# A change to a kernel

A Trainium2 kernel in raw Bass for eight cores. Each change is traced through the code before it is run; then its result is given, and at the end why.

## The inputs

From the reference program:

~~~python
D_MODEL = 1024
BATCH = 1
SEQ = 2048
DEPTH = 1
GRID_W = 64
CTX_LEN = 256
N_HEADS = 8
HEAD_DIM = 64
D_ATTN = N_HEADS * HEAD_DIM
D_HYENA = 512
HYENA_ORDER = 2
FILTER_HIDDEN = 64
POS_BANDS = 16
POS_FEATS = 1 + 2 * POS_BANDS
DECAY_TARGET = 1e-2
DECAY_FAST_PCT = 0.3
DECAY_SLOW_PCT = 1.5
D_FF = 2816
CONV_WIDTH = 3
WIN_ROWS = 8
WIN_COLS = 16
ROPE_BASE = 10000.0
RMS_EPS = 1e-6
N_BRANCHES = 2
N_MOD = 6
D_IN = 3 * D_ATTN + (HYENA_ORDER + 1) * D_HYENA + N_BRANCHES * D_MODEL
kernel_name = 'hybrid_na_hyena_convffn_dit_block'
~~~

The reference program's inputs, by name, type and shape, before any split over the cores:

~~~text
x: float32 [1, 2048, 1024]
c: float32 [1, 1024]
ctx: float32 [1, 256, 1024]
c_ctx: float32 [1024]
w_mod: float32 [1, 1024, 6144]
b_mod: float32 [1, 6144]
norm_mix_pre: float32 [1, 1024]
norm_mix_post: float32 [1, 1024]
norm_ffn_pre: float32 [1, 1024]
norm_ffn_post: float32 [1, 1024]
w_in: float32 [1, 1024, 5120]
b_in: float32 [1, 5120]
na_rpb: float32 [1, 8, 15, 31]
hy_conv_w: float32 [1, 3, 1536]
hy_conv_b: float32 [1, 1536]
hy_filt_w1: float32 [1, 33, 64]
hy_filt_b1: float32 [1, 64]
hy_filt_w2: float32 [1, 64, 64]
hy_filt_b2: float32 [1, 64]
hy_filt_w3: float32 [1, 64, 1024]
hy_filt_b3: float32 [1, 1024]
hy_sin_freq: float32 [1, 2, 64]
hy_decay: float32 [1, 2, 512]
hy_skip: float32 [1, 512]
w_o_na: float32 [1, 512, 1024]
w_o_hy: float32 [1, 512, 1024]
w_out: float32 [1, 1024, 1024]
ffn_w_up: float32 [1, 1024, 5632]
ffn_conv_w: float32 [1, 3, 5632]
ffn_conv_b: float32 [1, 5632]
ffn_w_down: float32 [1, 2816, 1024]
~~~

## The kernel

This version passes the check below. Parts that the changes do not touch are left out, as marked.

~~~python
from contextlib import ExitStack
import concourse.bass as bass
import numpy as np
from concourse import mybir
F32 = mybir.dt.float32
F32R = mybir.dt.float32r
ALU = mybir.AluOpType
ACT = mybir.ActivationFunctionType
AX = mybir.AxisListType
ds = bass.ds
P = 128
BANK = 512
CORES = 8
D_MODEL, SEQ, CTX = 1024, 2048, 256
KD = D_MODEL // P
# ... lines 16 to 18 left out
KH = D_HYENA // P
# ... lines 20 to 22 left out
RMS_EPS = 1e-6
MASKED = -1e30
OWN = SEQ // CORES
LOCAL = OWN + 2
# ... lines 27 to 37 left out
Q0, K0, V0, U0, X00, GATE0, IN_CHUNKS = 0, 4, 8, 12, 20, 24, 40
MOD_CHUNKS = 48
SH_MIX, SC_MIX, G_MIX, SH_FFN, SC_FFN, G_FFN = (KD * i for i in range(6))
BLK = OWN
NFFT = 2 * BLK
# ... lines 43 to 49 stand in the diff
_at = 0
for _name, _n in (("b_in", 40), ("b_mod", 48), ("mix_pre", 8), ("mix_post", 8), ("ffn_pre", 8), ("ffn_post", 8),
                  ("hy_w0", 12), ("hy_w1", 12), ("hy_w2", 12), ("hy_b", 12), ("skip", 4),
                  ("ff_w0", 44), ("ff_w1", 44), ("ff_w2", 44), ("ff_b", 44)):
    VEC[_name] = _at
    _at += _n
N_VEC = _at
EDGE, OWN_BLK, SIDE, SIGN = 0, 2, 2 + BLOCKS, 2 + 3 * BLOCKS
N_COREC = SIGN + 2
class Core:
# ... lines 60 to 66 stand in the diff
        return ctx.enter_context(nc.sbuf_tensor(f"{tag}_{name}", shape, dt))
    def ps(name, shape):
        return ctx.enter_context(nc.psum_tensor(f"{tag}_{name}", shape, F32))
    def sem(name):
        s = ctx.enter_context(nc.semaphore(f"{tag}_{name}"))
        sems.append(s)
        return s
    sb.tag = tag
# ... lines 75 to 88 left out
def setup_phase(nc, core):
    d = core.d
    with ExitStack() as ctx:
        sb, ps, sem, sems = scope(nc, ctx, "setup")
        const_in = sem("const_in")
        with nc.Block() as block:
            @block.sync
            def _(sp):
                sp.dma_start(core.vec[:, :], d["vec"]).then_inc(const_in, 16)
                sp.dma_start(core.corec[:, :], d["corec"]).then_inc(const_in, 16)
                sp.dma_start(core.mean[:, :], d["mean"]).then_inc(const_in, 16)
# ... lines 100 to 106 stand in the diff
    magic = float(1.5 * 2 ** 23)
    pi_below = 3.1415925
    N_T = SEQ // P
    CHAIN = 7
# ... lines 111 to 117 stand in the diff
        w3 = sb("w3", [P, 2 * D_HYENA])
        sines = sb("sines", [P, 2, half])
        hid = sb("hid", [P, 4])
        decay = sb("decay", [P, 2, D_HYENA])
        neg_t = sb("neg_t", [P, 2, N_T])
        drop = sb("drop", [P, 2, N_T])
# ... lines 124 to 126 left out
        wm = sb("wm", [P, WM, KD // 2, BANK])
        mod_row = sb("mod_row", [2, MOD1 * P])
        dec = sb("dec", [P, 4, D_HYENA])
        kc = sb("kc", [P, 2, 2, D_HYENA])
        kabs = sb("kabs", [P, KABS, D_HYENA])
# ... lines 132 to 140 stand in the diff
        ps_n = ps("ps_n", [P, BANK])
        x_in = [sem(f"x_in{h}") for h in range(2)]
        xl_in = [sem(f"xl_in{b}") for b in range(XL)]
        wm_in = [sem(f"wm_in{m}") for m in range(WM)]
        kc_stored = [sem(f"kc_stored{b}") for b in range(2)]
        x_sq, x_used, xl_sq, xl_used, ms_done, eps_added, rooted, rs_done = (
            sem(n) for n in ("x_sq", "x_used", "xl_sq", "xl_used", "ms_done", "eps_added", "rooted", "rs_done"))
        z_in, const_in, next_x = sem("z_in"), sem("const_in"), sem("next_x")
        ready, mm_layer, layer, wrap = (sem(n) for n in ("ready", "mm_layer", "layer", "wrap"))
        silu, wm_used, mod_mm, mod_out, mod_flip, mod_done = (sem(n) for n in ("silu", "wm_used", "mod_mm", "mod_out", "mod_flip", "mod_done"))
# ... lines 151 to 162 stand in the diff
        @block.sync
        def _(sp):
# ... lines 165 to 171 left out
            def load_mod(n):
                if n >= WM:
                    sp.wait_ge(wm_used, n - WM + 1)
# ... lines 175 to 193 left out
            sp.dma_start(core.ident[:, :], d["ident"]).then_inc(const_in, 16)
            for n in range(WM, 2 * GROUPS):
                load_mod(n)
            load_tokens(0)
            for k in range(KD):
                load_local(k)
# ... lines 200 to 207 stand in the diff
            sp.wait_ge(next_x, 16 * FIRST)
        @block.gpsimd
        def _(pool):
# ... lines 211 to 213 left out
            pool.memset(core.rs[:, :], 1.0).then_inc(ready, 1)
            pool.memset(ksum[:, :], 0.0).then_inc(ksum_done, 1)
            for n in range(2 * N_T):
                pool.wait_ge(kabs_done, n + 1)
                pool.wait_ge(ksum_done, n + 1)
                nc.gpsimd.tensor_tensor(ksum[:, :], ksum[:, :], kabs[:, n % KABS, :], ALU.add).then_inc(ksum_done, 1)
                k = SUMS.get(n - 1, 0)
# ... lines 221 to 227 stand in the diff
                if g >= 2:
                    pe.wait_ge(mod_out, g - 1)
                for h in range(2):
                    n = 2 * g + h
                    pe.wait_ge(wm_in[n % WM], 16 * (n // WM) + 16)
                    for k in range(KD // 2):
                        last = nc.tensor.matmul(ps_s[0:2, g % 2, :], core.cond[:, KD // 2 * h + k, :], wm[:, n % WM, k, :],
                                                start=(h == 0 and k == 0), stop=(h == 1 and k == KD // 2 - 1))
                    last.then_inc(wm_used, 1)
                pe.wait_ge(wm_used, 2 * g + 2)
                pe.sem_inc(mod_mm, 1)
# ... lines 239 to 244 left out
            def tile(n):
                t, s = divmod(n, 2)
                if t % (N_T // 2) == 0:
                    c = t // (N_T // 2)
                    if s == 0:
                        pe.wait_ge(layer, 3 + c)
                    else:
                        pe.wait_ge(moved[c], 16)
# ... lines 253 to 259 left out
            pe.wait_ge(silu, 1)
            for c in range(2):
# ... lines 262 to 269 stand in the diff
                    last = nc.tensor.matmul(ps_n[row:row + 32, 0:n], core.mean[:, 0:32], xl[:, k % XL, ds(lo, n)], start=(k == 0), stop=(k == KD - 1))
                last.then_inc(xl_used, 1)
            pe.wait_ge(layer, 4)
# ... lines 273 to 286 stand in the diff
                    for m in range(PER):
                        last = nc.tensor.matmul(mean_square[:, m:m + 1], xsum[:, ds(P * m, P)], core.mean[:, 0:1], start=True, stop=True)
                    last.then_inc(ms_done, 1)
            pe.wait_ge(ksum_done, 2 * N_T + 1)
            pe.wait_ge(eps_added, 2)
# ... lines 292 to 295 left out
        def _(act):
            def square(k):
                if k % (KD // 2) == 0:
                    act.wait_ge(x_in[k // (KD // 2)], 16)
# ... lines 300 to 308 stand in the diff
            def modulation(g):
                act.wait_ge(mod_mm, g + 1)
                nc.scalar.activation(mod_row[:, ds(BANK * g, BANK)], ps_s[0:2, g % 2, :], ACT.Copy).then_inc(mod_out, 1)
            act.wait_ge(z_in, 16 * N_Z)
            nc.scalar.activation(core.cond[:, :, :], cond[:, :, :], ACT.Silu).then_inc(silu, 1)
            def sine(n, c):
                act.wait_ge(wrap, CHAIN * (2 * n + c + 1))
                at = ds(quarter * c, quarter)
                if n == 0:
                    nc.scalar.activation(h1[:, at], turns[:, at], ACT.Sin).then_inc(layer, 1)
                    return
                nc.scalar.activation(h1[64:, at], turns[64:, at], ACT.Sin).then_inc(turned, 1)
                nc.scalar.activation(sines[0:64, 0, at], turns[0:64, at], ACT.Sin).then_inc(layer, 1)
                act.wait_ge(turned, c + 1)
                act.dma_start(sines[0:64, 1, at], h1[64:, at]).then_inc(moved[c], 16)
            sine(0, 0)
            modulation(0)
            sine(0, 1)
            modulation(1)
            act.wait_ge(const_in, 16 * N_CONST)
# ... lines 329 to 335 stand in the diff
                if n >= 4:
                    act.wait_ge(kc_done, n - 3)
                nc.scalar.activation(dec[:, n % 4, :], decay[:, s, :], ACT.Exp, bias=drop[:, s, t:t + 1], scale=neg_t[:, s, t:t + 1]).then_inc(dec_done, 1)
            def magnitudes(n):
                act.wait_ge(kc_done, n + 1)
                if n >= KABS:
                    act.wait_ge(ksum_done, n - KABS + 2)
                nc.scalar.activation(kabs[:, n % KABS, :], kc[:, n // 2 % 2, n % 2, :], ACT.Abs).then_inc(kabs_done, 1)
            def store(t):
                if t < 2:
                    for s in range(2):
                        act.wait_ge(kc_done, 2 * t + s + 1)
                        act.dma_start(d["kc"][BLOCKS * (1 - s), t], kc[:, t % 2, s, :]).then_inc(kc_stored[t % 2], 16)
# ... lines 349 to 353 left out
            for n in range(2 * N_T + LAG):
                if n < 2 * N_T:
                    decays(n)
                if n >= 5 and n % 2 == 1:
# ... lines 358 to 373 stand in the diff
            act.wait_ge(next_stored, 16)
        @block.vector
        def _(dve):
            done = [0]
            def chain(ins):
# ... lines 379 to 385 stand in the diff
                    at = ds(quarter * c, quarter)
                    y, w = h2[:, at], turns[:, at]
                    dve.wait_ge(mm_layer, 2 * n + c + 1)
                    if n:
                        dve.wait_ge(layer, c + 1)
# ... lines 391 to 397 left out
            for t in range(N_T):
                r, b = t // 2, t % 2
                for s in range(2):
                    n = 2 * t + s
                    if n == FLIP_AT + 2:
                        dve.wait_ge(mod_flip, 1)
# ... lines 404 to 409 stand in the diff
                    if t in (2, 3):
# ... lines 411 to 420 left out
                dve.wait_ge(part, t if t > 2 else 2)
# ... lines 422 to 438 stand in the diff
    d, vec, u, x_group = core.d, core.vec, core.u, core.x_group
# ... lines 440 to 459 stand in the diff
        block_ctx = ExitStack()
        block = block_ctx.enter_context(nc.Block())
        jobs = [(g, c) for g in range(GROUPS) for c in range(CHUNKS)]
# ... lines 463 to 473 left out
        def target(g, c, lo, hi):
            q, second = divmod(c, 2)
# ... lines 476 to 483 stand in the diff
                    sp.dma_start(x_group[:, g % 2, k, :], d["x"][k][:, ds(BANK * g, BANK)]).then_inc(x_in[g - 2][k], 16)
        @block.gpsimd
        def _(pool):
# ... lines 487 to 494 stand in the diff
                    pool.wait_ge(x_used, KD * (g - 1) + k)
                    nc.gpsimd.tensor_tensor(xsum[:, :], xsum[:, :], sq[:, k % 2, :], ALU.add).then_inc(x_used, 1)
# ... lines 497 to 504 stand in the diff
                pe.wait_ge(x_used, KD * g)
                for m in range(PER):
                    last = nc.tensor.matmul(ms[:, PER * g + m:PER * g + m + 1], xsum[:, ds(P * m, P)], core.mean[:, 0:1], start=True, stop=True)
                last.then_inc(ms_done, 1)
# ... lines 509 to 512 left out
            pe.wait_ge(ones_set, 1)
# ... lines 514 to 543 left out
        def _(act):
            def high(g, k):
# ... lines 546 to 548 left out
                nc.scalar.activation(act_hi[:, slot(g, k), :], x_group[:, g % 2, k, :], ACT.Identity, bias=col[:, 1, k:k + 1]).then_inc(act_hi_done, 1)
            def square(g, k):
                if g >= 2:
                    act.wait_ge(x_in[g - 2][k], 16)
                if k == 0:
                    if g >= 2:
                        act.wait_ge(ms_done, g - 1)
                    nc.scalar.activation(xsum[:, :], x_group[:, g % 2, k, :], ACT.Square).then_inc(x_used, 1)
                    return
                if k >= 3:
                    act.wait_ge(x_used, KD * (g - 1) + k - 1)
                elif g >= 2:
# ... lines 561 to 577 stand in the diff
                nc.scalar.activation(target(g, c, 0, BANK), acc[:, j % BANKS, :], ACT.Identity, bias=const[:, 0, c:c + 1],
                                     scale=vec[:, VEC["hy_w2"] + c:VEC["hy_w2"] + c + 1]).then_inc(centre, 1)
# ... lines 580 to 586 stand in the diff
                    nc.scalar.activation(rs[:, g + 1, :], rs[:, g + 1, :], ACT.Sqrt).then_inc(rooted, 1)
                if c == SPREAD_AT:
                    for k in range(KD):
# ... lines 590 to 599 stand in the diff
                for m in range(PER):
                    nc.vector.tensor_scalar(diag[:, ds(P * m, P)], core.ident[:, :], src[:, m:m + 1], None, ALU.mult).then_inc(diag_done, 1)
            def scale(g, k):
                t = x_group[:, g % 2, k, :]
                nc.vector.scalar_tensor_tensor(t, t, col[:, 0, k:k + 1], rs_all[:, :], ALU.mult, ALU.mult).then_inc(scaled, 1)
            def low(g, k):
                dve.wait_ge(act_hi_done, KD * g + k + 1)
                nc.vector.scalar_tensor_tensor(act_lo[:, slot(g, k), :], x_group[:, g % 2, k, :], col[:, 1, k:k + 1],
                                               act_hi[:, slot(g, k), :].bitcast(F32), ALU.add, ALU.subtract).then_inc(act_lo_done, 1)
# ... lines 609 to 615 stand in the diff
                    else:
                        dve.wait_ge(own_step, last_of[q])
# ... lines 618 to 647 stand in the diff
                steps[0] += 1
            def conv(j):
                g, c = jobs[j]
                q, second = divmod(c, 2)
# ... lines 652 to 655 left out
                after(stt(o[:, 1:], x[:, 0:BANK - 1], taps("hy_w1", c), o[:, 1:], ALU.mult, ALU.add))
                if g:
                    old = carry[:, (g - 1) % 2, c, :]
                    after(stt(o[:, 0:1], old[:, 1:2], taps("hy_w1", c), o[:, 0:1], ALU.mult, ALU.add))
                dve.wait_ge(conv_step, steps[0])
                if g:
                    after(stt(o[:, 0:2], old, taps("hy_w0", c), o[:, 0:2], ALU.mult, ALU.add))
                else:
                    after(tt(o[:, 1:2], o[:, 1:2], const[:, 1, c:c + 1], ALU.subtract))
                if g == GROUPS - 1:
                    end, new = target(g, c, BANK, BANK + 1), carry[:, g % 2, c, :]
                    after(nc.vector.tensor_scalar(end, new[:, 1:2], taps("hy_w1", c), const[:, 3, c:c + 1], ALU.mult, ALU.add))
                    dve.wait_ge(conv_step, steps[0])
                    after(stt(end, new[:, 0:1], taps("hy_w0", c), end, ALU.mult, ALU.add))
                stt(o[:, 2:], x[:, 0:BANK - 2], taps("hy_w0", c), o[:, 2:], ALU.mult, ALU.add).then_inc(conv_done, 1)
                if second:
                    width = BANK + (1 if g == GROUPS - 1 else 0)
                    mine = u[:, q, ds(BANK * g, width)]
# ... lines 674 to 685 stand in the diff
                    dve.wait_ge(ms_done, g + 1)
                    nc.vector.tensor_scalar(rs[:, g + 1, :], ms[:, ds(PER * (g + 1), PER)], RMS_EPS, None, ALU.add).then_inc(eps_added, 1)
                    dve.wait_ge(rooted, g + 1)
                    nc.vector.reciprocal(rs[:, g + 1, :], rs[:, g + 1, :]).then_inc(rs_done, 1)
                    dve.wait_ge(rs_done, g + 1)
                    diagonal(g + 1, rs[:, g + 1, :])
                if g < GROUPS - 1 and c == SPREAD_AT:
                    dve.wait_ge(spread, g + 2)
                    for k in range(KD):
# ... lines 695 to 701 stand in the diff
def hyena_phase(nc, core):
    d, vec, u = core.d, core.vec, core.u
# ... lines 704 to 708 left out
    with ExitStack() as ctx:
        sb, ps, sem, sems = scope(nc, ctx, "hy")
# ... lines 711 to 723 left out
        u_own = core.u_own
        x_own, w_own = sb("x_own", [P, KD, NQ]), sb("w_own", [P, WQ, KD, P])
        pick, col = sb("pick", [P, 2, P]), sb("col", [P, 3, KD])
# ... lines 727 to 732 left out
            sem(n) for n in ("flipped", "ut_done", "spec_mm", "even_out", "spec_done", "k_step", "prods", "pool_prods", "summed"))
# ... lines 734 to 739 stand in the diff
        block_ctx = ExitStack()
        block = block_ctx.enter_context(nc.Block())
        flat = lambda t: t.rearrange("p f c -> p (f c)")
        work = [("half", 0)] + [w for i in range(1, HALVES) for w in (("half", i), ("block", BLOCKS - i))]
        made = {w: n + 1 for n, w in enumerate(work)}
# ... lines 745 to 879 left out
        def _(dve):
            sign, minus = core.corec[:, SIGN:SIGN + 1], core.corec[:, SIGN + 1:SIGN + 2]
            re, im = slice(0, 2), slice(2, 4)
            tt = nc.vector.tensor_tensor
            def spectrum(n, dst):
# ... lines 885 to 887 left out
                tt(dst[:, 0:FT:2, :], even[:, n % 2, :, :], odd, ALU.add).then_inc(spec_done, 1)
                tt(dst[:, 1:FT:2, :], even[:, n % 2, :, :], odd, ALU.subtract).then_inc(spec_done, 1)
            nc.vector.tensor_scalar(col[:, 2, :], core.mod[:, SC_MIX:SC_MIX + KD, 0], 1.0, None, ALU.add).then_inc(cols, 1)
# ... lines 891 to 896 stand in the diff
            for k in range(KD):
                nc.vector.scalar_tensor_tensor(x_own[:, k, :], x_own[:, k, :], col[:, 0, k:k + 1], own[:, QB - 1, 0:NQ], ALU.mult, ALU.mult
                                               ).then_inc(own_scaled, 1)
            spectrum(0, spec_d[:, 0, :, :])
            for i in range(1, HALVES):
# ... lines 902 to 916 left out
                for n, a, b in ((0, re, re), (2, re, im), (3, im, re)) + (((1, im, im),) if i % 2 else ()):
                    tt(prod[:, i % 2, n, :], flat(us[:, a, :]), flat(ks[:, b, :]), ALU.mult).then_inc(prods, 1)
            y_im = flat(total[:, im, :])
            dve.wait_ge(prods, by_vector(BLOCKS))
            dve.wait_ge(summed, 4 * (BLOCKS - 1))
            for n in range(2):
                if n:
                    dve.wait_ge(last_summed, 1)
                tt(y_im, y_im, prod[:, BLOCKS % 2, 2 + n, :], ALU.add).then_inc(last_summed, 1)
            dve.wait_ge(ends_in, 32 * BLOCKS)
            tt(ends[:, 0, :], ends[:, 0, :], ends[:, 1, :], ALU.add).then_inc(corr_step, 1)
# ... lines 928 to 933 stand in the diff
                dve.wait_ge(scaled, q + 1)
                dve.wait_ge(inv_mm, q + 1)
                nc.vector.scalar_tensor_tensor(core.y_hy[:, q, :], sums[:, q // 2, q % 2, 0:LOCAL], core.rnorm[:, q:q + 1], u_own[:, q, :],
# ... lines 937 to 939 left out
        def _(pool):
            re, im = slice(0, 2), slice(2, 4)
            y_re, y_im = flat(total[:, re, :]), flat(total[:, im, :])
            tt = nc.gpsimd.tensor_tensor
# ... lines 944 to 970 left out
class Ring:
    def __init__(self, nc, sb, sem, slots, before=0):
        self.nc, self.slots, self.before = nc, slots, before
# ... lines 974 to 979 left out
        self.hi_done, self.ready, self.used = sem("w_hi_done"), sem("w_ready"), sem("w_used")
    def load(self, sp, c, src, used=None):
        if c >= self.slots:
            sp.wait_ge(self.used, c - self.slots + 1 if used is None else used)
        sp.dma_start(self.raw[:, c % self.slots, :, :], src).then_inc(self.come[c % self.slots], 16)
    def split_hi(self, act, c, there=None):
        slot = c % self.slots
        if there is None:
            act.wait_ge(self.come[slot], 16 * ((c - self.before) // self.slots) + 16)
        self.nc.scalar.activation(self.hi[:, slot, :, :], self.raw[:, slot, :, :] if there is None else there, ACT.Copy).then_inc(self.hi_done, 1)
    def split_lo(self, pool, c, there=None):
        slot = c % self.slots
        pool.wait_ge(self.hi_done, c + 1)
        self.nc.gpsimd.tensor_tensor(self.lo[:, slot, :, :], self.raw[:, slot, :, :] if there is None else there,
                                     self.hi[:, slot, :, :].bitcast(F32), ALU.subtract).then_inc(self.ready, 1)
def local_phase(nc, core):
    d, vec, mod, corec = core.d, core.vec, core.mod, core.corec
    NQ = REACH
    BANKS = 6
    WM = 5
    MOD1, MOD2 = G_MIX, MOD_CHUNKS
    GROUPS = (MOD2 - MOD1) * P // BANK
    PER = BANK // P
    with ExitStack() as ctx:
        sb, ps, sem, sems = scope(nc, ctx, "loc")
        ring = Ring(nc, sb, sem, 4)
# ... lines 1006 to 1015 left out
        col = sb("col", [P, 2, 3, KD])
# ... lines 1017 to 1028 left out
        ones_set, mod_step, mod_mm, mod_done = (sem(n) for n in ("ones_set", "mod_step", "mod_mm", "mod_done"))
        part_in = [sem(f"part_in{b}") for b in range(2)]
        qp_in = sem("qp_in")
        cols, spread, rs_copied, scaled, act_hi_done, act_lo_done = (
            sem(n) for n in ("cols", "spread", "rs_copied", "scaled", "act_hi_done", "act_lo_done"))
# ... lines 1034 to 1037 left out
        banks, before, user, at_bank = [], [], {}, 0
# ... lines 1039 to 1062 left out
        def _(sp):
            sp.dma_start(pick[:, :, :], d["pick"][:, 0:3, :]).then_inc(pick_in, 16)
            def load(c):
                ring.load(sp, c, d["w_in"][order[c]], last_job[c - ring.slots] + 1 if c >= ring.slots else 0)
# ... lines 1067 to 1087 left out
        def _(pe):
# ... lines 1089 to 1106 left out
            def modulation(g):
                pe.wait_ge(mod_step, KD * (g + 1))
                for n in range(PER):
                    last = nc.tensor.matmul(ms[:, 0, PER * g + n:PER * g + n + 1], mod_sum[:, g % 2, ds(P * n, P)], ones[:, :], start=True, stop=True)
                last.then_inc(mod_mm, 1)
# ... lines 1112 to 1208 left out
        def _(dve):
            nc.vector.tensor_scalar(q_bias[:, :], vec[:, VEC["b_in"] + Q0:VEC["b_in"] + Q0 + KH], HEAD_DIM ** -0.5, None, ALU.mult).then_inc(q_biased, 1)
# ... lines 1211 to 1215 left out
                nc.vector.tensor_tensor(col[:, m, 0, :], col[:, m, 2, :], vec[:, VEC["mix_pre"]:VEC["mix_pre"] + KD], ALU.mult).then_inc(cols, 1)
            win_halves = lambda n: x_win[:, n, :].rearrange("p (h t) -> p h t", h=2)
            def scale(n):
                if n < KD:
                    dve.wait_ge(x_in[n], 16)
                    nc.vector.scalar_tensor_tensor(win_halves(n), win_halves(n), col[:, 0, 0, n:n + 1], ms[:, :, 0:HALF_WIN], ALU.mult, ALU.mult
                                                   ).then_inc(scaled, 1)
                else:
                    dve.wait_ge(rs_copied, 1)
                    dve.wait_ge(c_in, 16)
                    nc.vector.scalar_tensor_tensor(x_ctx[:, n - KD, :], x_ctx[:, n - KD, :], col[:, 1, 0, n - KD:n - KD + 1], rs_ctx[:, :],
                                                   ALU.mult, ALU.mult).then_inc(scaled, 1)
# ... lines 1228 to 1241 left out
            tt = nc.vector.tensor_tensor
# ... lines 1243 to 1266 left out
                nc.vector.tensor_scalar(o, x[:, 1:LOCAL + 1], at("hy_w1"), at("hy_b"), ALU.mult, ALU.add).then_inc(x0_step, 1)
                dve.wait_ge(x0_step, 3 * n + 2)
                nc.vector.scalar_tensor_tensor(o, x[:, 0:LOCAL], at("hy_w0"), o, ALU.mult, ALU.add).then_inc(x0_step, 1)
                dve.wait_ge(x0_step, 3 * n + 3)
                nc.vector.scalar_tensor_tensor(o, x[:, 2:LOCAL + 2], at("hy_w2"), o, ALU.mult, ALU.add).then_inc(x0_done, 1)
# ... lines 1272 to 1292 left out
def attention_phase(nc, core):
    d, vec = core.d, core.vec
# ... lines 1295 to 1299 left out
    with ExitStack() as ctx:
        sb, ps, sem, sems = scope(nc, ctx, "att")
# ... lines 1302 to 1316 left out
        core.early = sb("early", [P, EARLY, KD, P])
# ... lines 1318 to 1459 left out
        def dest(pt, u, bank):
            h, a = divmod(u, TILES)
            cols, buf = slice(P * a, P * a + P), pt[:, h % 2, :, :]
# ... lines 1463 to 1600 left out
def merge_phase(nc, core):
    d, vec, mod, corec = core.d, core.vec, core.mod, core.corec
    BANKS = 6
    N_W = 2 * KD
    with ExitStack() as ctx:
        sb, ps, sem, sems = scope(nc, ctx, "merge")
        ring = core.ring
# ... lines 1608 to 1612 left out
        sq, table_ahead = sb("sq", [P, 2, LOCAL]), sb("table_ahead", [P, 1])
        rs, col = core.rs_mix, core.col
# ... lines 1615 to 1621 left out
        cols, in_split_hi, in_split_lo, gates_on, mixed_done, mix_hi_done, mix_lo_done = (
            sem(n) for n in ("cols", "in_split_hi", "in_split_lo", "gates_on", "mixed_done", "mix_hi_done", "mix_lo_done"))
        evac, squared, ms_mm, eps_added, rooted, rs_done, scaled, x1_done = (
# ... lines 1625 to 1652 left out
        def _(pe):
# ... lines 1654 to 1665 left out
            def mean_square(m, n):
# ... lines 1667 to 1753 left out
def up_phase(nc, core):
    d, vec = core.d, core.vec
    BANKS = 8
    N = 2 * FF_CHUNKS
    with ExitStack() as ctx:
        sb, ps, sem, sems = scope(nc, ctx, "up")
        ring = core.ring
# ... lines 1761 to 1764 left out
        corec, branch, x1, norm_col, rs = core.corec, core.branch, core.x1, core.col, core.rs_mix
# ... lines 1766 to 1771 left out
        col = lambda name, c: vec[:, VEC[name] + c:VEC[name] + c + 1]
# ... lines 1773 to 1828 left out
        def _(dve):
            def scale(n):
                nc.vector.scalar_tensor_tensor(branch[:, n, :], x1[:, n, :], norm_col[:, 0, n:n + 1], rs[:, 1, :], ALU.mult, ALU.mult).then_inc(normed, 1)
# ... lines 1832 to 1843 left out
            def low(k):
                dve.wait_ge(hid_hi, k + 1)
                nc.vector.tensor_tensor(core.hid_lo[:, k, :], hid[:, k % 2, :], core.hid_hi[:, k, :].bitcast(F32), ALU.subtract).then_inc(hid_lo, 1)
# ... lines 1847 to 1866 left out
def down_phase(nc, core):
    d, vec, mod = core.d, core.vec, core.mod
    with ExitStack() as ctx:
        sb, ps, sem, sems = scope(nc, ctx, "down")
        ring = core.ring
        S, mm_done, base = ring.slots, ring.used, 2 * KD + 2 * FF_CHUNKS
        out = sb("out", [P, KD, OWN])
        sq = sb("sq", [P, KD, OWN])
        rs = sb("rs", [P, OWN])
        gain, table_ahead = sb("gain", [P, KD]), sb("table_ahead", [P, 1])
        acc = ps("acc", [P, KD, BANK])
        out_mm, evac, squared, ms_done, eps_added, rooted, rs_done, gained, scaled, final = (
# ... lines 1879 to 1948 left out
def layer_program(nc, d):
    core = Core(nc, d)
    core.raw, core.low = {}, {}
    d["kc"] = nc.dram_tensor("scratch_kc", (HALVES, 2, P, D_HYENA), F32).ap()
    d["kc_next"] = nc.dram_tensor("scratch_kc_next", (1, D_HYENA), F32).ap()
    with ExitStack() as ctx:
        def sb(stack, name, shape, dt=F32):
            return stack.enter_context(nc.sbuf_tensor(name, shape, dt))
        core.out_stored = ctx.enter_context(nc.semaphore("out_stored"))
        core.vec, core.corec = sb(ctx, "vec", [P, N_VEC]), sb(ctx, "corec", [P, N_COREC])
        core.mod, core.rnorm = sb(ctx, "mod", [P, MOD_CHUNKS, 2]), sb(ctx, "rnorm", [P, KH])
        core.mean, core.ident = sb(ctx, "mean", [P, P]), sb(ctx, "ident", [P, P])
        core.cond, core.rs = sb(ctx, "cond", [P, KD, 2]), sb(ctx, "rs", [P, BANK])
        setup_phase(nc, core)
        with ExitStack() as s:
# ... lines 1964 to 1967 left out
            core.low["kv"], = views(("kv_lo", [P, KH * WIN + KEY_TILES * D_ATTN], F32R))
            core.x1, core.ffn_hi, core.ffn_lo, core.rs_mix, core.col = views(
                ("x1", [P, KD, LOCAL]), ("ffn_hi", [P, KD, LOCAL], F32R), ("ffn_lo", [P, KD, LOCAL], F32R), ("rs_mix", [P, 2, LOCAL]), ("col", [P, 4, KD]))
# ... lines 1971 to 1977 stand in the diff
            core.x0_proj = sb(s, "x0_proj", [P, KH, REACH])
            core.y_na = core.x0_proj[:, :, 0:LOCAL]
            hyena_phase(nc, core)
            core.low["kx"], core.low["q"], core.low["q_rot"] = views(*((f"{name}_lo", shape, F32R) for name, shape in KEPT))
# ... lines 1982 to 1989 left out
            sb_ring, _ps, sem_ring, _sems = scope(nc, s, "ring")
# ... lines 1991 to 2018 left out
def shared_constants():
# ... lines 2020 to 2025 left out
    low = np.arange(NFFT // 4) + 0.5
# ... lines 2027 to 2037 left out
def core_constants(c):
    f = np.float32
    a = {}
    corec = np.zeros((P, N_COREC), f)
# ... lines 2042 to 2063 left out
    for i, ch in enumerate(np.tile(HEAD_ORDER, 2)):
# ... lines 2065 to 2093 left out
def laid_out(x, c, ctx, c_ctx, w_mod, b_mod, norm_mix_pre, norm_mix_post, norm_ffn_pre, norm_ffn_post,
# ... lines 2095 to 2100 left out
    def cols(v):
# ... lines 2102 to 2122 left out
    a["w_in"] = tiles(in_order(w_in[0]))
# ... lines 2124 to 2150 left out
~~~

## The check

Each version is built for the chip and then run in the instruction-level simulator with its race detector on. The run must end, and the outputs must be finite and agree with the reference within bounds. A version can fail by a data race, a semaphore race, a deadlock, NaN or inf, wrong values, a read of memory that it has not written, or a refusal by the build. The simulator fills memory that was never written with NaN and refuses most reads of bytes that still belong to an earlier tile.

## Change 1, to the kernel above

~~~diff
--- before.py
+++ after.py
@@ -43,7 +43,7 @@
 BLOCKS = SEQ // BLK
 HALVES = BLOCKS + 1
 FT = NFFT // P
-FIRST = 2
+FIRST = 8
 EARLY = 2
 HEAD_ORDER = np.arange(HEAD_DIM).reshape(2, 2, 16).transpose(1, 0, 2).reshape(-1)
 VEC = {}
@@ -60,7 +60,7 @@
     def __init__(self, nc, dram):
         self.nc, self.d = nc, dram
     def first_weights(self, c):
-        return self.u[:, 0, ds(KD * P * c, KD * P)].rearrange("p (k c) -> p k c", c=P)
+        return self.u[:, c // 2, ds(KD * P * (c % 2), KD * P)].rearrange("p (k c) -> p k c", c=P)
 def scope(nc, ctx, tag):
     sems = []
     def sb(name, shape, dt=F32):
@@ -100,7 +100,7 @@
                 sp.wait_ge(const_in, 48)
         clear(nc, sems)
 def filter_phase(nc, core):
-    d = core.d
+    d, vec, col = core.d, core.vec, core.norm_col
     half, quarter = SEQ, SEQ // 2
     two_pi_1, two_pi_2 = 6.28125, 0.0019350051879882812
     two_pi_3 = float(np.float64(2 * np.pi) - two_pi_1 - two_pi_2)
@@ -111,7 +111,7 @@
     FEATS = 2 * POS_BANDS + 1
     MOD1 = 2 * KD
     GROUPS, PER = MOD1 * P // BANK, BANK // P
-    WM, XL, KABS, LAG = 4, 2, 4, 3
+    WM, XL, KABS, LAG, SQ = 4, 3, 4, 3, 4
     with ExitStack() as ctx:
         sb, ps, sem, sems = scope(nc, ctx, "filt")
         z, w1, w2 = sb("z", [2 * FEATS, half]), sb("w1", [2 * FEATS, P]), sb("w2", [P, P])
@@ -132,9 +132,9 @@
         ksel = sb("ksel", [P, 2, D_HYENA])
         knext = sb("knext", [1, D_HYENA])
         ksum = sb("ksum", [P, D_HYENA])
-        sq, xsum = sb("sq", [P, 2, BANK]), sb("xsum", [P, BANK])
+        sq, xsum = sb("sq", [P, SQ, BANK]), sb("xsum", [P, BANK])
         xl = sb("xl", [P, XL, WIN + CTX])
-        rs = core.rs_first
+        rs, diag = sb("rs", [P, PER]), core.diag_first
         ps_h = ps("ps_h", [P, half])
         ps_s = ps("ps_s", [P, 2, BANK])
         ps_m = ps("ps_m", [P, BANK])
@@ -151,12 +151,14 @@
         zeroed, turned, tile_mm, dec_done, kc_done, kabs_done, ksum_done, part, sel_done, next_stored = (
             sem(n) for n in ("zeroed", "turned", "tile_mm", "dec_done", "kc_done", "kabs_done", "ksum_done", "part", "sel_done", "next_stored"))
         norm_mm, norm_done = sem("norm_mm"), sem("norm_done")
+        consts, cols, diag_done = sem("consts"), sem("cols"), sem("diag_done")
         moved = [sem(f"moved{c}") for c in range(2)]
         N_Z, N_CONST = 1 + 3 * 2 + 1, 2 + 2 + 3
         sel0 = lambda r: core.corec[:, SIDE + r:SIDE + r + 1]
         sel1 = lambda r: core.corec[:, SIDE + BLOCKS + r:SIDE + BLOCKS + r + 1]
         SUMS = {2 * k + 10: k for k in range(KD)}
-        MEAN_AT, FLIP_AT, LOCAL_AT = 28, 6, 12
+        MOD_AT = {6: 2, 10: 3}
+        MEAN_AT, FLIP_AT, LOCAL_AT = 28, 14, 14
         mean_square = ps_m[:, ds(2 * MOD1, PER)]
         block_ctx = ExitStack()
         block = block_ctx.enter_context(nc.Block())
@@ -200,8 +202,10 @@
             for h in range(2):
                 sp.wait_ge(x_in[h], 16)
             load_tokens(1)
+            sp.wait_ge(layer, 4)
+            for c in range(2):
+                sp.wait_ge(moved[c], 16)
             for c in range(FIRST):
-                sp.wait_ge(kabs_done, 2 * N_T - 6 + 2 * c)
                 sp.dma_start(core.first_weights(c), d["w_in"][U0 + c]).then_inc(next_x, 16)
             for h in range(2):
                 sp.wait_ge(x_in[h], 32)
@@ -221,7 +225,7 @@
                 if k:
                     pool.wait_ge(x_sq, k)
                     pool.wait_ge(x_used, k)
-                    nc.gpsimd.tensor_tensor(xsum[:, :], xsum[:, :], sq[:, k % 2, :], ALU.add).then_inc(x_used, 1)
+                    nc.gpsimd.tensor_tensor(xsum[:, :], xsum[:, :], sq[:, k % SQ, :], ALU.add).then_inc(x_used, 1)
         @block.tensor
         def _(pe):
             def modulation(g):
@@ -262,8 +266,6 @@
                 modulation(c)
                 pe.wait_ge(layer, c + 1)
                 filter_layer(1, c)
-            for g in range(2, GROUPS):
-                modulation(g)
             def local_squares(k):
                 pe.wait_ge(xl_sq, k + 1)
                 for row, lo, n in ((0, 0, HALF_WIN), (32, HALF_WIN, HALF_WIN), (64, WIN, CTX)):
@@ -273,14 +275,16 @@
             pe.wait_ge(ready, 3)
             for n in range(2 * N_T):
                 tile(n)
+                if n in MOD_AT:
+                    modulation(MOD_AT[n])
                 if n == FLIP_AT:
                     pe.wait_ge(mod_out, GROUPS)
                     pe.wait_ge(const_in, 16 * N_CONST)
                     for c in range(MOD1):
                         last = nc.tensor.transpose(ps_m[:, 2 * c:2 * c + 2], mod_row[:, P * c:P * c + P], core.ident[0:2, 0:2])
                     last.then_inc(mod_flip, 1)
-                if n % 2 == 0 and 0 <= (n - LOCAL_AT) // 2 < KD:
-                    local_squares((n - LOCAL_AT) // 2)
+                if n % 2 == 0 and 0 <= (n - LOCAL_AT - 2) // 2 < KD:
+                    local_squares((n - LOCAL_AT - 2) // 2)
                 if n == MEAN_AT:
                     pe.wait_ge(mod_done, 1)
                     pe.wait_ge(x_used, KD)
@@ -300,9 +304,9 @@
                 if k == 0:
                     nc.scalar.activation(xsum[:, :], core.x_group[:, 0, 0, :], ACT.Square).then_inc(x_used, 1)
                     return
-                if k >= 3:
-                    act.wait_ge(x_used, k - 1)
-                nc.scalar.activation(sq[:, k % 2, :], core.x_group[:, 0, k, :], ACT.Square).then_inc(x_sq, 1)
+                if k > SQ:
+                    act.wait_ge(x_used, k - SQ + 1)
+                nc.scalar.activation(sq[:, k % SQ, :], core.x_group[:, 0, k, :], ACT.Square).then_inc(x_sq, 1)
             def local_square(k):
                 act.wait_ge(xl_in[k % XL], 32 * (k // XL) + 32)
                 nc.scalar.activation(xl[:, k % XL, :], xl[:, k % XL, :], ACT.Square).then_inc(xl_sq, 1)
@@ -329,7 +333,6 @@
             nc.scalar.activation(decay[:, :, :], decay[:, :, :], ACT.Abs).then_inc(ready, 1)
             sine(1, 0)
             sine(1, 1)
-            modulation(2)
             act.wait_ge(ready, 3)
             def decays(n):
                 t, s = divmod(n, 2)
@@ -358,16 +361,17 @@
                     store((n - 5) // 2)
                 if n >= LAG:
                     magnitudes(n - LAG)
-                if n == 1:
-                    modulation(GROUPS - 1)
+                if n - 2 in MOD_AT:
+                    modulation(MOD_AT[n - 2])
                 if n in SUMS:
                     square(SUMS[n])
                 if n % 2 == 1 and 0 <= (n + 1 - LOCAL_AT) // 2 < KD:
                     local_square((n + 1 - LOCAL_AT) // 2)
+            act.wait_ge(eps_added, 1)
+            nc.scalar.activation(rs[:, :], rs[:, :], ACT.Sqrt).then_inc(rooted, 1)
             for t in range((2 * N_T + LAG - 6) // 2 + 1, N_T):
                 store(t)
             act.wait_ge(eps_added, 2)
-            nc.scalar.activation(rs[:, :], rs[:, :], ACT.Sqrt).then_inc(rooted, 1)
             nc.scalar.activation(core.rs[:, :], core.rs[:, :], ACT.Sqrt).then_inc(rooted, 1)
             for b in range(2):
                 act.wait_ge(kc_stored[b], 16 * (N_T // 2 + 1))
@@ -379,7 +383,21 @@
                 ins.then_inc(wrap, 1)
                 done[0] += 1
                 dve.wait_ge(wrap, done[0])
+            tt = nc.vector.tensor_tensor
+            const, b_in = core.const, vec[:, VEC["b_in"] + U0:VEC["b_in"] + U0 + 2 * KH]
+            per_chunk = lambda name: vec[:, VEC[name]:VEC[name] + 2 * KH]
             dve.memset(w3[FILTER_HIDDEN:, :], 0.0).then_inc(zeroed, 1)
+            tt(const[:, 0, :], per_chunk("hy_w0"), per_chunk("hy_w1"), ALU.add).then_inc(consts, 1)
+            tt(const[:, 1, :], per_chunk("hy_w0"), b_in, ALU.mult)
+            tt(const[:, 2, :], per_chunk("hy_w2"), b_in, ALU.mult)
+            dve.wait_ge(consts, 1)
+            tt(const[:, 0, :], const[:, 0, :], per_chunk("hy_w2"), ALU.add).then_inc(consts, 1)
+            dve.wait_ge(consts, 2)
+            tt(const[:, 0, :], const[:, 0, :], b_in, ALU.mult).then_inc(consts, 1)
+            dve.wait_ge(consts, 3)
+            tt(const[:, 0, :], const[:, 0, :], per_chunk("hy_b"), ALU.add).then_inc(consts, 1)
+            dve.wait_ge(consts, 4)
+            tt(const[:, 3, :], const[:, 0, :], const[:, 2, :], ALU.subtract)
             dve.memset(sines[FILTER_HIDDEN:, :, :], 1.0).then_inc(ready, 1)
             for n in range(2):
                 for c in range(2):
@@ -404,6 +422,14 @@
                         nc.vector.tensor_tensor(core.mod[:, 0:MOD1, :], ps_m[:, 0:2 * MOD1].rearrange("p (c v) -> p c v", v=2),
                                                 core.vec[:, VEC["b_mod"]:VEC["b_mod"] + MOD1].unsqueeze(2).broadcast_to((P, MOD1, 2)), ALU.add
                                                 ).then_inc(mod_done, 1)
+                        dve.wait_ge(mod_done, 1)
+                        nc.vector.tensor_scalar(col[:, 2, :], core.mod[:, SC_MIX:SC_MIX + KD, 0], 1.0, None, ALU.add).then_inc(cols, 1)
+                        nc.vector.tensor_copy(col[:, 1, :], core.mod[:, SH_MIX:SH_MIX + KD, 0]).then_inc(cols, 1)
+                        dve.wait_ge(cols, 1)
+                        tt(col[:, 0, :], col[:, 2, :], vec[:, VEC["mix_pre"]:VEC["mix_pre"] + KD], ALU.mult).then_inc(cols, 1)
+                    if n == 2 * N_T - 1:
+                        dve.wait_ge(ms_done, 1)
+                        nc.vector.tensor_scalar(rs[:, :], mean_square, RMS_EPS, None, ALU.add).then_inc(eps_added, 1)
                     dve.wait_ge(tile_mm, n + 1)
                     if t >= 2:
                         dve.wait_ge(kabs_done, n - 3)
@@ -422,17 +448,19 @@
                 if t == 2:
                     nc.vector.scalar_tensor_tensor(knext[:, :], kc[0:1, b, 1, :], sel0(r)[0:1, :], knext[:, :], ALU.mult, ALU.add)
                 nc.vector.scalar_tensor_tensor(ksel[:, b, :], kc[:, b, 1, :], sel1(r), ksel[:, b, :], ALU.mult, ALU.add).then_inc(sel_done, 1)
-            dve.wait_ge(ms_done, 1)
-            nc.vector.tensor_scalar(rs[:, :], mean_square, RMS_EPS, None, ALU.add).then_inc(eps_added, 1)
             dve.wait_ge(xl_used, KD)
             nc.vector.tensor_scalar(core.rs[0:64, 0:HALF_WIN], ps_n[0:64, 0:HALF_WIN], RMS_EPS, None, ALU.add)
             nc.vector.tensor_scalar(core.rs[64:96, 0:CTX], ps_n[64:96, 0:CTX], RMS_EPS, None, ALU.add).then_inc(eps_added, 1)
             dve.wait_ge(rooted, 1)
             nc.vector.reciprocal(rs[:, :], rs[:, :]).then_inc(rs_done, 1)
+            dve.wait_ge(rs_done, 1)
+            for m in range(PER):
+                nc.vector.tensor_scalar(diag[:, ds(P * m, P)], core.ident[:, :], rs[:, m:m + 1], None, ALU.mult).then_inc(diag_done, 1)
             dve.wait_ge(norm_mm, 1)
             nc.vector.reciprocal(core.rnorm[:, :], ps_n[:, 0:KH]).then_inc(norm_done, 1)
             dve.wait_ge(norm_done, 1)
-            dve.wait_ge(rs_done, 1)
+            dve.wait_ge(diag_done, PER)
+            dve.wait_ge(cols, 3)
         block_ctx.close()
         clear(nc, sems)
 def hyena_input_phase(nc, core):
@@ -440,20 +468,20 @@
     CHUNKS = 2 * KH
     GROUPS, PER = SEQ // BANK, BANK // P
     SLOTS_X, BANKS, OUTER = 14, 6, 2
-    SQ_AT, MEAN_AT, SPREAD_AT = (0, 1), 4, 5
+    SQ_AT, MEAN_AT, SPREAD_AT = (0, 1, 2, 3), 4, 5
     with ExitStack() as ctx:
         sb, ps, sem, sems = scope(nc, ctx, "hyin")
         act_hi, act_lo = sb("act_hi", [P, SLOTS_X, BANK], F32R), sb("act_lo", [P, SLOTS_X, BANK], F32R)
         ring = Ring(nc, sb, sem, CHUNKS, FIRST)
         conv_v, carry = sb("conv_v", [P, 2, BANK + 1]), sb("carry", [P, 2, CHUNKS, 2])
         sq, xsum = sb("sq", [P, 2, BANK]), sb("xsum", [P, BANK])
-        diag, all_ones, rs = sb("diag", [P, BANK]), sb("all_ones", [P, P]), sb("rs", [P, GROUPS, PER])
-        col, const = sb("col", [P, 3, KD]), sb("const", [P, 4, CHUNKS])
+        diag, all_ones, rs = core.diag_first, sb("all_ones", [P, P]), sb("rs", [P, GROUPS, PER])
+        col, const = core.norm_col, core.const
         acc = ps("acc", [P, BANKS, BANK])
         rs_all, ms = ps("rs_all", [P, BANK]), ps("ms", [P, BANK])
         x_in = [[sem(f"x_in{g}_{k}") for k in range(KD)] for g in range(2, GROUPS)]
-        ones_set, cols, consts, x_sq, x_used, ms_done, eps_added, rooted, rs_done, diag_done, spread = (
-            sem(n) for n in ("ones_set", "cols", "consts", "x_sq", "x_used", "ms_done", "eps_added", "rooted", "rs_done", "diag_done", "spread"))
+        ones_set, x_sq, x_used, ms_done, eps_added, rooted, rs_done, diag_done, spread = (
+            sem(n) for n in ("ones_set", "x_sq", "x_used", "ms_done", "eps_added", "rooted", "rs_done", "diag_done", "spread"))
         scaled, act_hi_done, act_lo_done, act_used = (sem(n) for n in ("scaled", "act_hi_done", "act_lo_done", "act_used"))
         mm_done, centre, carried, conv_step, conv_done, u_done, padded, own_step, own_rs_done = (
             sem(n) for n in ("mm_done", "centre", "carried", "conv_step", "conv_done", "u_done", "padded", "own_step", "own_rs_done"))
@@ -476,8 +504,6 @@
             return conv_v[:, q % 2, lo:hi] if second else u[:, q, BANK * g + lo:BANK * g + hi]
         @block.sync
         def _(sp):
-            for c in range(FIRST, CHUNKS):
-                ring.load(sp, c, d["w_in"][U0 + c])
             for g in range(2, GROUPS):
                 for k in range(KD):
                     sp.wait_ge(act_lo_done, KD * (g - 2) + k + 1)
@@ -487,8 +513,6 @@
             pool.memset(all_ones[:, :], 1.0).then_inc(ones_set, 1)
             for c in range(FIRST):
                 ring.split_lo(pool, c, core.first_weights(c))
-            for c in range(FIRST, CHUNKS):
-                ring.split_lo(pool, c)
             for g in range(1, GROUPS):
                 for k in range(1, KD):
                     pool.wait_ge(x_sq, (KD - 1) * (g - 1) + k)
@@ -497,8 +521,8 @@
         @block.tensor
         def _(pe):
             def spread_rms(g):
-                pe.wait_ge(diag_done, PER * (g + 1))
                 if g:
+                    pe.wait_ge(diag_done, PER * g)
                     pe.wait_ge(scaled, KD * g)
                 nc.tensor.matmul(rs_all[:, :], all_ones[:, :], diag[:, :], start=True, stop=True).then_inc(spread, 1)
             def mean_square(g):
@@ -561,17 +585,15 @@
                     act.wait_ge(x_used, KD * (g - 1))
                 nc.scalar.activation(sq[:, k % 2, :], x_group[:, g % 2, k, :], ACT.Square).then_inc(x_sq, 1)
             ring.split_hi(act, 0, core.first_weights(0))
-            act.wait_ge(cols, 3)
             for k in range(KD):
                 high(0, k)
-                if k == 0:
-                    ring.split_hi(act, 1, core.first_weights(1))
-            for c in range(FIRST, CHUNKS):
-                ring.split_hi(act, c)
-            act.wait_ge(consts, 5)
+                if k + 1 < FIRST:
+                    ring.split_hi(act, k + 1, core.first_weights(k + 1))
             for j, (g, c) in enumerate(jobs):
                 q, second = divmod(c, 2)
                 act.wait_ge(mm_done, j + 1)
+                if g == 0 and not second:
+                    act.wait_ge(ring.ready, c + 2)
                 if second and KH * g + q >= 2:
                     act.wait_ge(u_done, KH * g + q - 1)
                 nc.scalar.activation(carry[:, g % 2, c, :], acc[:, j % BANKS, BANK - 2:BANK], ACT.Copy).then_inc(carried, 1)
@@ -580,7 +602,7 @@
                 if g == GROUPS - 1:
                     continue
                 if c in SQ_AT:
-                    for k in range(KD // 2 * SQ_AT.index(c), KD // 2 * SQ_AT.index(c) + KD // 2):
+                    for k in range(2 * SQ_AT.index(c), 2 * SQ_AT.index(c) + 2):
                         square(g + 1, k)
                 if c == MEAN_AT:
                     act.wait_ge(eps_added, g + 1)
@@ -590,10 +612,8 @@
                         high(g + 1, k)
         @block.vector
         def _(dve):
-            mod, tt = core.mod, nc.vector.tensor_tensor
-            per_chunk = lambda name: vec[:, VEC[name]:VEC[name] + CHUNKS]
+            tt = nc.vector.tensor_tensor
             taps = lambda name, c: vec[:, VEC[name] + c:VEC[name] + c + 1]
-            b_in = vec[:, VEC["b_in"] + U0:VEC["b_in"] + U0 + CHUNKS]
             def diagonal(g, src):
                 if g:
                     dve.wait_ge(spread, g)
@@ -609,7 +629,7 @@
             made, last_of = [0], {}
             def own_tokens(q, g):
                 own = core.u_own[:, q, :]
-                for j in range(2 * g - 1 if g else 0, 2 * g + 1 if g < GROUPS - 1 else BLOCKS):
+                for j in range(2 * g - 1 if g else 0, 2 * g + 1):
                     part, mine = u[:, q, ds(BLK * j, LOCAL)], core.corec[:, OWN_BLK + j:OWN_BLK + j + 1]
                     if j == 0:
                         nc.vector.tensor_scalar(own, part, mine, None, ALU.mult).then_inc(own_step, 1)
@@ -618,30 +638,6 @@
                         nc.vector.scalar_tensor_tensor(own, part, mine, own, ALU.mult, ALU.add).then_inc(own_step, 1)
                     made[0] += 1
                     last_of[q] = made[0]
-            diagonal(0, core.rs_first)
-            nc.vector.tensor_scalar(col[:, 2, :], mod[:, SC_MIX:SC_MIX + KD, 0], 1.0, None, ALU.add).then_inc(cols, 1)
-            nc.vector.tensor_copy(col[:, 1, :], mod[:, SH_MIX:SH_MIX + KD, 0]).then_inc(cols, 1)
-            dve.wait_ge(cols, 2)
-            tt(col[:, 0, :], col[:, 2, :], vec[:, VEC["mix_pre"]:VEC["mix_pre"] + KD], ALU.mult).then_inc(cols, 1)
-            dve.wait_ge(cols, 3)
-            dve.wait_ge(spread, 1)
-            scale(0, 0)
-            for k in range(KD):
-                if k + 1 < KD:
-                    scale(0, k + 1)
-                low(0, k)
-            tt(const[:, 0, :], per_chunk("hy_w0"), per_chunk("hy_w1"), ALU.add).then_inc(consts, 1)
-            tt(const[:, 1, :], per_chunk("hy_w0"), b_in, ALU.mult)
-            tt(const[:, 2, :], per_chunk("hy_w2"), b_in, ALU.mult)
-            dve.wait_ge(consts, 1)
-            tt(const[:, 0, :], const[:, 0, :], per_chunk("hy_w2"), ALU.add).then_inc(consts, 1)
-            dve.wait_ge(consts, 2)
-            tt(const[:, 0, :], const[:, 0, :], b_in, ALU.mult).then_inc(consts, 1)
-            dve.wait_ge(consts, 3)
-            tt(const[:, 0, :], const[:, 0, :], per_chunk("hy_b"), ALU.add).then_inc(consts, 1)
-            dve.wait_ge(consts, 4)
-            tt(const[:, 3, :], const[:, 0, :], const[:, 2, :], ALU.subtract).then_inc(consts, 1)
-            nc.vector.reciprocal(core.rs[:, :], core.rs[:, :]).then_inc(own_rs_done, 1)
             steps = [0]
             def after(ins):
                 ins.then_inc(conv_step, 1)
@@ -674,12 +670,14 @@
                     dve.wait_ge(conv_done, j + 1)
                     dve.wait_ge(conv_step, steps[0])
                     tt(mine, mine, conv_v[:, q % 2, 0:width], ALU.mult).then_inc(u_done, 1)
-                    dve.wait_ge(u_done, KH * g + q + 1)
+                    if g < GROUPS - 1:
+                        dve.wait_ge(u_done, KH * g + q + 1)
                     if g == 0:
                         for edge in (0, SEQ + 1):
                             dve.memset(u[:, q, edge:edge + 1], 0.0).then_inc(padded, 1)
                         dve.wait_ge(padded, 2 * q + 2)
-                    own_tokens(q, g)
+                    if g < GROUPS - 1:
+                        own_tokens(q, g)
             for j, (g, c) in enumerate(jobs):
                 conv(j)
                 if g < GROUPS - 1 and c == MEAN_AT:
@@ -695,7 +693,7 @@
                         scale(g + 1, k)
                     for k in range(KD):
                         low(g + 1, k)
-            dve.wait_ge(own_step, BLOCKS * KH)
+            nc.vector.reciprocal(core.rs[:, :], core.rs[:, :]).then_inc(own_rs_done, 1)
             dve.wait_ge(own_rs_done, 1)
         block_ctx.close()
         clear(nc, sems)
@@ -734,6 +732,7 @@
         last_summed = sem("last_summed")
         firsts, firsts_out, corr_step, inv_mm, scaled, y_done = (
             sem(n) for n in ("firsts", "firsts_out", "corr_step", "inv_mm", "scaled", "y_done"))
+        own_step = sem("own_step")
         pick_in, own_in, cols, spread, own_scaled, own_done, own_mm, own_out = (
             sem(n) for n in ("pick_in", "own_in", "cols", "spread", "own_scaled", "own_done", "own_mm", "own_out"))
         w_own_in = [sem(f"w_own_in{b}") for b in range(WQ)]
@@ -891,6 +890,12 @@
             nc.vector.tensor_copy(col[:, 1, :], core.mod[:, SH_MIX:SH_MIX + KD, 0]).then_inc(cols, 1)
             dve.wait_ge(cols, 2)
             nc.vector.tensor_tensor(col[:, 0, :], col[:, 2, :], vec[:, VEC["mix_pre"]:VEC["mix_pre"] + KD], ALU.mult).then_inc(cols, 1)
+            for n, j in enumerate(range(BLOCKS - 3, BLOCKS)):
+                for q in range(KH):
+                    if n:
+                        dve.wait_ge(own_step, KH * (n - 1) + q + 1)
+                    nc.vector.scalar_tensor_tensor(u_own[:, q, :], u[:, q, ds(BLK * j, LOCAL)], core.corec[:, OWN_BLK + j:OWN_BLK + j + 1], u_own[:, q, :],
+                                                   ALU.mult, ALU.add).then_inc(own_step, 1)
             dve.wait_ge(own_in, 16)
             dve.wait_ge(spread, 1)
             dve.wait_ge(cols, 3)
@@ -928,6 +933,7 @@
             dve.wait_ge(corr_step, 1)
             dve.wait_ge(firsts_out, 1)
             tt(corr[:, :], corr[:, :], ends[:, 0, :], ALU.mult).then_inc(corr_step, 1)
+            dve.wait_ge(own_step, 3 * KH)
             for q in range(KH):
                 nc.vector.tensor_scalar(u_own[:, q, :], u_own[:, q, :], vec[:, VEC["skip"] + q:VEC["skip"] + q + 1], None, ALU.mult).then_inc(scaled, 1)
             for q in range(KH):
@@ -1971,7 +1977,8 @@
             core.u = sb(s, "u", [P, KH, SEQ + 2])
             core.u_own = core.y_hy = sb(s, "u_own", [P, KH, LOCAL])
             with ExitStack() as t:
-                core.rs_first, core.x_group = sb(t, "rs_first", [P, BANK // P]), sb(t, "x_group", [P, 2, KD, BANK])
+                core.diag_first, core.x_group = sb(t, "diag_first", [P, BANK]), sb(t, "x_group", [P, 2, KD, BANK])
+                core.norm_col, core.const = sb(t, "norm_col", [P, 3, KD]), sb(t, "const", [P, 4, 2 * KH])
                 filter_phase(nc, core)
                 hyena_input_phase(nc, core)
             core.gates = sb(s, "gates", [P, 2 * KD, LOCAL])
~~~

### Trace

1. Hunks, in order.
- `FIRST` goes from 2 to 8; `first_weights` spreads chunks over rows `c // 2` of `core.u`.
- Filter phase: `XL` 3, `SQ` 4, `diag` and `rs` replace `rs_first`; new semaphores `consts`, `cols`, `diag_done`; `MOD_AT`, `FLIP_AT` and `LOCAL_AT` move.
- SP: the weight loads wait on `layer` and `moved` in place of `kabs_done`.
- Pool, PE and ACT: `sq` slots modulo 4, `modulation(2)` and `(3)` after tiles 6 and 10, local squares later, the first `Sqrt` earlier.
- DVE in the filter phase now makes `const`, `col`, `rs` and the first diagonal.
- Input phase: ring loads removed, the `cols` and `consts` waits removed, squares spread over four chunks, a `ring.ready` wait added, and a large block at the head of the DVE program removed.
- `own_tokens` is skipped in the last group; blocks 5 to 7 move to `hyena_phase` under `own_step`.
- `layer_program` allocates `diag_first`, `norm_col` and `const`.

2. Do eight chunks fit in `core.u`? A chunk is KD * P = 1024 floats. Chunk 7 takes row 3, columns 1024 to 2047, of `[P, KH, 2050]`. Chunk 0 takes row 0, columns 0 to 1023. No two chunks overlap, and indices are in bounds.

3. Can the centre tap overwrite a raw weight? In group 0, `target(0, c)` for even c writes `u[:, q, 0:512]`, while row q holds chunks c and c + 1. ACT has `act.wait_ge(ring.ready, c + 2)`: c = 0 waits 2, c = 2 waits 4, c = 6 waits 8. `ready` rises once per `split_lo`, in chunk order, and each follows `hi_done`. Odd c writes `conv_v`. The new wait closes this.

4. `split_hi` for c = 0 to 7: one call before the loop, then k + 1 = 1 to 7 inside it. Eight in all, which matches Pool's `range(FIRST)`. With `there` given, no `come` wait is used. Balanced.

5. `sq` reuse in the filter phase: k = 1 to 4 use slots 1, 2, 3, 0 for the first time. k = 5 waits `x_used` 2, which Pool's addition k = 1 gives after reading slot 1; k = 7 waits 4, given by k = 3. Closed.

6. `modulation(2)` is issued after tile 6, and ACT copies at n = 8; `modulation(3)` after tile 10, copied at n = 12. PE at 14 waits `mod_out` 4, and DVE at n = 16 waits `mod_flip`. `modulation(3)` waits `mod_out` 2, already given by the first two copies. Local squares: ACT n = 13 makes k = 0, PE uses it at n = 16; the last is ACT n = 27, PE n = 30, below 32. No cycle appears there.

7. `rs`: PE at 28 gives `ms_done` 1 after `mod_done` and `x_used` 8. DVE at n = 31 waits for it and gives `eps_added` 1; `Sqrt` waits 1, the reciprocal waits `rooted` 1, the four diagonal writes wait `rs_done`, and the phase end waits `diag_done` 4. ACT is the only producer of `rooted`, and its first increment is this `Sqrt`. `col` ends under `cols` 3. The chain on `const` waits 1, 2, 3, 4 before `const[:, 3, :]`. All of these but `x_used` have one producing engine.

8. Which work left with the DVE head of the input phase? The removed lines include `diagonal(0, core.rs_first)`, the `cols` and `consts` chains, `own_rs_done`, and also:
`scale(0, 0)`
`for k in range(KD):` with `scale(0, k + 1)` and `low(0, k)`.
The diagonal, `col` and `const` have new homes in the filter phase, and the reciprocal of `core.rs` stands at the end. Do the scaling and the low parts of group 0 have one? The filter-phase additions write only `const`, `col`, `rs` and `diag`. The hunk at new line 638 adds nothing: it goes from `last_of[q] = made[0]` straight to `steps = [0]`. The remaining calls are `scale(g + 1, k)` and `low(g + 1, k)`, whose smallest group is 1.

9. Are the counts that depend on it unchanged? `scaled` is incremented only in `scale`; `act_lo_done` only in `low`. PE's `spread_rms(0)` now needs no wait and gives `spread` 1. `spread_rms(1)` still has `pe.wait_ge(scaled, KD * g)`, that is 8. DVE issues no `scale` until g = 0, c = `SPREAD_AT` = 5, and there `dve.wait_ge(spread, g + 2)` asks for 2 first. `spread` 2 comes only from `spread_rms(1)`. So PE needs `scaled` 8, which needs DVE past `spread` 2, which needs PE past `scaled` 8. `scaled` stays at 0. This cycle is in printed lines.

10. Is the stall reached even earlier? `high(0, k)` and the group 0 matmuls have their waits in lines 546 to 548 and 514 to 543, which are left out. Whichever they are, step 9's cycle cannot be passed. SP also stops at g = 2, k = 0: `sp.wait_ge(act_lo_done, 1)` needs a `low` that only runs after the same point.

11. Remaining places. `diag_done` in the input phase now counts from group 1: PE waits 4 for g = 1, and DVE's `diagonal(1)` gives 4. In `hyena_phase` the accumulations run n = 0, 1, 2 over four q; n = 1, q = 0 waits 1 and n = 2, q = 3 waits 8. The scaling by `skip` waits 12 = 3 * KH. Blocks 5, 6, 7 complement groups 0 to 2, which cover 0 to 4. Consistent.

12. Space: `xl` gains a slot, `sq` two banks (4096 bytes), `diag` moves out; the full sum cannot be formed from the printed lines. Operands of the new DVE instructions are plain SBUF or one PSUM input, which the Trainium skill (PSUM page) allows.

13. Weighing: the filter phase appears to finish cleanly, and nothing printed points to an earlier refusal or race. In the input phase group 0 is never scaled or split low, and PE and DVE wait on each other on every schedule. The expected first failure is a hang; an unprinted race or a space refusal ahead of it is the lesser possibility.

Verdict before the run: it deadlocks (chance of passing: 2 in 100).

### Result

The version deadlocked.

~~~text
DeadlockException: Deadlock detected!
simulate(): machine quiescent with 24 timeline(s) still parked — deadlock:
  core 0 I-1064: parked on SemWait { wait: SyncWait { sync_type: semaphore, id: 189, ant_name: Some("hyin_act_lo_done"), wait_mode: sem_ge_imm, wait_value: Some(1), wait_reg: None }, receive_overhead_ns: 0 }
  core 0 I-1101: parked on SemWait { wait: SyncWait { sync_type: semaphore, id: 159, ant_name: Some("hyin_w_hi_done"), wait_mode: sem_ge_imm, wait_value: Some(2), wait_reg: None }, receive_overhead_ns: 35 }
  core 0 I-1182: parked on SemWait { wait: SyncWait { sync_type: semaphore, id: 189, ant_name: Some("hyin_act_lo_done"), wait_mode: sem_ge_imm, wait_value: Some(1), wait_reg: None }, receive_overhead_ns: 12 }
  core 0 I-2047: parked on SemWait { wait: SyncWait { sync_type: semaphore, id: 187, ant_name: Some("hyin_scaled"), wait_mode: sem_ge_imm, wait_value: Some(1), wait_reg: None }, receive_overhead_ns: 8 }
[cut]
~~~

## Why change 1 failed

Another version passed the same check. Against the failing version:

~~~diff
--- before.py
+++ after.py
@@ -638,6 +638,12 @@
                         nc.vector.scalar_tensor_tensor(own, part, mine, own, ALU.mult, ALU.add).then_inc(own_step, 1)
                     made[0] += 1
                     last_of[q] = made[0]
+            dve.wait_ge(spread, 1)
+            scale(0, 0)
+            for k in range(KD):
+                if k + 1 < KD:
+                    scale(0, k + 1)
+                low(0, k)
             steps = [0]
             def after(ins):
                 ins.then_inc(conv_step, 1)
~~~

The change deletes the only code that scales and low-splits group 0: `scale(0, 0)` and the loop over `scale(0, k + 1)` and `low(0, k)`. Every remaining call has group `g + 1`, so nothing raises `scaled` or `act_lo_done` before group 0's results exist.

The printed waits fit this. I-2047, likely ACT in `high(0, 0)` (its wait is not printed), is parked on `hyin_scaled` 1. ACT issued `split_hi` for chunk 0 only, so `hi_done` stays at 1, and I-1101, Pool's `split_lo` for chunk 1, waits for 2. SP waits for `KD * (g - 2) + k + 1` = 1 at g = 2, k = 0. The other instruction parked on `act_lo_done` 1 is likely PE's, ahead of its first product. DVE likely waits in `conv(0)` for PE or ACT; the message is cut there. DVE alone can raise both counts, so the ring is closed.

The added block restores `dve.wait_ge(spread, 1)`, eight `scale` calls and eight `low` calls. That cures the fault: the counts rise because the data is made. The rule comes from the code: a `wait_ge` needs an increment that is not itself behind that wait. The same missing increments would hang a chip, a cause that the Trainium skill's page on hangs lists as an unsatisfiable set of semaphore waits (chip not run).

The trace in hindsight. The forecast was right. Step 8 decided it: it listed `scale(0, 0)` and the `low(0, k)` loop among the removed lines and found no new home for them. Step 9 then showed that `scaled` stays at 0.

The cycle in step 9, over `spread` 2 and `scaled` 8, stands in the code but is not where the run stopped: ACT is parked at `scaled` 1 and Pool at `w_hi_done` 2. Step 10 left open an earlier stall, and the result confirms it; its SP wait of 1 matches the message. Step 10 rested in part on left-out lines for the wait in `high`; the cycle in step 9 holds wherever `spread_rms(1)` is called, since its wait on `scaled` stands before its increment of `spread`. The passing run settles the absence of a space refusal, left open in steps 12 and 13.

To carry over. When a prologue moves from one phase to an earlier one, list every call in the removed block and find its new home, then check that the first trip's waits still have a producer, since a loop that handles `g + 1` never serves group 0.
